# A change to a kernel

A Trainium2 kernel in Tile. Each change is traced through the code before it is run; then its result is given, and at the end why.

## The inputs

From the reference program:

~~~python
D_MODEL = 2048
BATCH = 1
SEQ = 256
DEPTH = 1
GRID_W = 64
GM_GROUPS = 8
GM_HEAD = 128
GM_WIDTH = GM_GROUPS * GM_HEAD
CHUNK = 128
NA_HEADS = 16
NA_HEAD_DIM = 64
NA_WIDTH = NA_HEADS * NA_HEAD_DIM
NA_KR = 8
NA_KC = 16
N_BRANCH = 2
IN_COLS = 2 * GM_WIDTH + 3 * NA_WIDTH + N_BRANCH * D_MODEL
D_FF = 5504
CONV_W = 3
RMS_EPS = 1e-6
LN_EPS = 1e-5
NEG_INF = -1e30
kernel_name = "hybrid_gmlp_natten_convffn_encoder"
_drawn_inputs = setup_inputs
def setup_inputs(seed: int = 0) -> dict:
    key = jax.random.key(seed)
    ks = jax.random.split(key, 17)
    f32 = jnp.float32
    n = lambda k, s: jax.random.normal(k, s, f32)
    return {
        "x": n(ks[0], (BATCH, SEQ, D_MODEL)),
        "norm_mix": 1.0 + 0.1 * n(ks[1], (DEPTH, D_MODEL)),
        "w_in": n(ks[2], (DEPTH, D_MODEL, IN_COLS)) * D_MODEL ** -0.5,
        "gm_ln_g": 1.0 + 0.1 * n(ks[3], (DEPTH, GM_WIDTH)),
        "gm_ln_b": 0.01 * n(ks[4], (DEPTH, GM_WIDTH)),
        "gm_w_s": n(ks[5], (DEPTH, GM_GROUPS, CHUNK, CHUNK)) * CHUNK ** -0.5,
        "gm_b_s": 1.0 + 0.1 * n(ks[6], (DEPTH, GM_GROUPS, CHUNK)),
        "na_rpb": 0.5 * n(ks[7], (DEPTH, NA_HEADS, 2 * NA_KR - 1, 2 * NA_KC - 1)),
        "w_branch": n(ks[8], (DEPTH, GM_WIDTH + NA_WIDTH, D_MODEL)) * GM_WIDTH ** -0.5,
        "w_out": n(ks[9], (DEPTH, D_MODEL, D_MODEL)) * D_MODEL ** -0.5,
        "norm_ffn": 1.0 + 0.1 * n(ks[10], (DEPTH, D_MODEL)),
        "w_up": n(ks[11], (DEPTH, D_MODEL, 2 * D_FF)) * D_MODEL ** -0.5,
        "conv_k": n(ks[12], (DEPTH, CONV_W, 2 * D_FF)) * CONV_W ** -0.5,
        "conv_b": 0.01 * n(ks[13], (DEPTH, 2 * D_FF)),
        "w_down": n(ks[14], (DEPTH, D_FF, D_MODEL)) * D_FF ** -0.5,
        "norm_final": 1.0 + 0.1 * n(ks[15], (D_MODEL,)),
    }
def setup_inputs(seed=0):
    import zlib
    import numpy as np
    out = dict(_drawn_inputs(seed))
    spreads = {}
    factors = {'gm_ln_b': 8.0, 'conv_b': 8.0}
    for name, (base, spread) in spreads.items():
        noise = np.random.default_rng([zlib.crc32(name.encode()), seed]).standard_normal(out[name].shape)
        drawn = base * np.exp(spread * noise) if base else spread * noise
        out[name] = __import__('jax').numpy.asarray(drawn.astype(out[name].dtype))
    for name, factor in factors.items():
        out[name] = (out[name] * factor).astype(out[name].dtype)
    return out
~~~

## The kernel

This version passes the check below. Parts that the changes do not touch are left out, as marked.

~~~python
from contextlib import ExitStack
import concourse.bass as bass
import concourse.tile as tile
from concourse import mybir
from concourse._compat import with_exitstack
from concourse.masks import make_identity
F32 = mybir.dt.float32
F32R = mybir.dt.float32r
AF = mybir.ActivationFunctionType
OP = mybir.AluOpType
AX = mybir.AxisListType
PSUM = bass.MemoryType.PSUM
T = 256
D = 2048
NT = T // 128
KD = D // 128
GMW = 1024
GMG = 8
HEADS = 16
NAW = 1024
DFF = 5504
NF = DFF // 128
IN_COLS = 2 * GMW + 3 * NAW + 2 * D
U0, V0, Q0, K0, VA0, GA0, GB0 = 0, 1024, 2048, 3072, 4096, 5120, 7168
RPB_R, RPB_C = 15, 31
NEG = -1e30
ROWS = T // 64
NBLK = 4
WIN = 32
WIN0 = (0, 8, 24, 32)
UNION = 40
HPG = 4
RUN = (ROWS - 1) * RPB_C + WIN
RMS_EPS = 1e-6
LN_EPS = 1e-5
LOAD_AHEAD = 5
SPLIT_AHEAD = 3
WAKE = 14
V_QUADS, V_ORDER = ((5,), (0, 1, 6, 7, 8, 9, 10, 11, 12, 13, 2, 3, 4, 5, 14, 15))
VA_QUADS, VA_ORDER = ((2, 4, 6), (6, 7, 0, 1, 2, 3, 10, 11, 4, 5, 14, 15, 12, 13, 8, 9))
X_TURN = ((0, 0), (3, 1), (4, 2), (5, 3), (1, 4), (2, 5), (6, 6), (7, 9))
SPLIT_TO = (2, 4, 4, 7, 8, 8, 11, 12, 12)
STATS_AT, NORM_AT, LN_AT, LATE_AT, ATTN_AT = ((7, 8, 10, 11, 13, 14, 15, 16), 17, 31, 33, 2)
LOAD_ROWS, LOAD_WS, LOAD_LN, LOAD_LATE = ((8, 11, 14, 17), 30, (24, 26, 28), 20)
GELU_AT = (21, 18)
X_SUMS = ((1, 5, 6), (2, 12, 13), (6, 18, 19))
GATE_KEPT, GATE_MADE = (1, 2, 6), 4
# ... lines 48 to 56 stand in the diff
DOWN_PAIRS = (3, 5, 7, 9, 10, 12, 14, 16, 17, 19)
DOWN_QUADS = (DOWN_PAIRS, (2, 4, 6, 8, 9, 11, 13, 14, 16, 18))
@with_exitstack
def trunk_kernel(ctx, tc, x, x_t, vecs, w_in, ln_g, ln_b, w_st, b_s, rpb, w_branch, w_out, w_up, w_down,
                 norm_final, out):
    nc = tc.nc
    ctx.enter_context(tc.manual_schedule())
    def pool(name, side="left", bufs=1, space=None):
        kw = {} if space is None else {"space": space}
        st = ExitStack()
        p = st.enter_context(tc.tile_pool(name=name, bufs=bufs, side=side, reuse_waits="tile", **kw))
        return p, st
    def keep(name, side="left", bufs=1, space=None):
        p, st = pool(name, side, bufs, space)
        ctx.push(st)
        return p
    psum = keep("psum", bufs=8, space=PSUM)
    const = keep("const")
    wpool = keep("weights")
    tmp = keep("tmp")
    hpool = keep("hT")
    ypool, y_st = pool("yT", "right")
    junk = tmp.tile([128, 512], F32, name="junk")
    def bank():
        return psum.tile([128, 512], F32, name="bank")
    pieces = []
    def plan(src, row0, nk, blocks):
        first = len(pieces)
        for k in range(0, nk, 2):
            pieces.append((src, row0 + k * 128, min(2, nk - k), blocks, 128 * src.shape[-1]))
        return first
    def plan_wide(src, row0, order, c0):
        first = len(pieces)
        for k in order:
# ... lines 91 to 97 stand in the diff
        while n_loaded[0] < min(n, len(pieces)):
            i = n_loaded[0]
            n_loaded[0] += 1
            if i in preload:
# ... lines 102 to 107 stand in the diff
                for k in range(kn):
                    nc.sync.dma_start(w[:, k, :cn], src[r0:r0 + 128, c0 + k * step:c0 + k * step + cn])
            elif nb == 1:
                nc.sync.dma_start(
                    w[:, :kn, :cn],
                    bass.AP(tensor=src.tensor, offset=src.offset + r0 * ld + c0,
                            ap=[[ld, 128], [step, kn], [1, cn]]))
            else:
                for b in range(nb):
                    nc.sync.dma_start(
                        w[:, :kn, b * cn:(b + 1) * cn],
                        bass.AP(tensor=src.tensor, offset=src.offset + r0 * ld + c0 + b * cs,
                                ap=[[ld, 128], [step, kn], [1, cn]]))
            raw[i] = w
            if i in whole:
                whole[i] = w
    def split_to(n):
        while n_split[0] < min(n, len(pieces)):
            i = n_split[0]
            n_split[0] += 1
            src, r0, kn, (c0, cn, nb, cs), step = pieces[i]
            w = raw.pop(i)
            h = wpool.tile([128, 2, 512], F32R, name="whi", bufs=SPLIT_AHEAD + 1)
            l = wpool.tile([128, 2, 512], F32R, name="wlo", bufs=SPLIT_AHEAD + 1)
            m = cn * nb
            def part(k):
                nc.scalar.activation(h[:, k, :m], w[:, k, :m], AF.Copy)
                nc.vector.tensor_sub(l[:, k, :m], w[:, k, :m], h[:, k, :m].bitcast(F32))
            if i in units:
                part(slice(0, units[i]))
            elif i == 1:
                part(slice(0, 1))
                part(slice(1, 2))
            elif i:
                part(slice(0, kn))
            else:
                part(slice(0, 1))
                x_split(1)
                part(slice(1, 2))
            split_t[i] = (h, l)
    tasks = {}
    preload = {}
    def at(i, f):
        tasks.setdefault(i, []).append(f)
    cur = [0]
    def run_tasks(i):
# ... lines 154 to 164 left out
    def natural(src, row0, nk, c0, cn, acts, done):
        n0 = plan(src, row0, nk, (c0, cn, 1, 0))
        return ("nat", n0, nk, cn, acts, done)
    def stationary(src, row0, nk, c0, cn, nb, cs, acts, done):
        n0 = plan(src, row0, nk, (c0, cn, nb, cs))
        return ("ws", n0, nk, cn * nb, acts, done)
    def spread_products(g, ps, i, h, l):
        kind, n0, nk, m, acts, done = g
        k0 = 2 * (i - n0)
        def high(k):
            for b, p in enumerate(ps):
                nc.tensor.matmul(p, h[:, k - k0, b * 128:(b + 1) * 128], acts(k), start=k == 0, stop=k == nk - 1)
        def low(k):
            for b, p in enumerate(ps):
                nc.tensor.matmul(p[:, :T], l[:, k - k0, b * 128:(b + 1) * 128], acts(k)[:, 0, :],
                                 start=False, stop=False)
        last = k0 + 2 >= nk
        for k in range(k0, min(k0 + 2, nk)):
            if k < nk - 1:
                high(k)
            lows.append(lambda k=k: low(k))
        if len(lows) == 4 or last:
            while lows:
                lows.pop(0)()
        if last:
            high(nk - 1)
    def products(g, ps, i, b, h, l):
        kind, n0, nk, m, acts, done = g
        k0 = 2 * (i - n0)
        for kk in range(min(2, nk - k0)):
            k = k0 + kk
            a = acts(k)
            st, sp = k == 0, k == nk - 1
            p = ps[b][:, :m]
            xh = a[:, 0, b * 128:(b + 1) * 128]
            xl = a[:, 1, b * 128:(b + 1) * 128]
            nc.tensor.matmul(p, xh, h[:, kk, :m], start=st, stop=False)
            nc.tensor.matmul(p, xl, h[:, kk, :m], start=False, stop=False)
            nc.tensor.matmul(p, xh, l[:, kk, :m], start=False, stop=sp)
    lows = []
    def run_group(g, by_block=0):
        kind, n0, nk, m, acts, done = g
        nblk = NT if kind == "nat" else m // 128
        n1 = n0 + (nk + 1) // 2
        ps = None
        for i in range(n0, n1 - by_block):
            begin(i)
            h, l = split_t.pop(i)
            if ps is None:
                ps = [bank() for _ in range(nblk)]
            if kind == "ws":
                spread_products(g, ps, i, h, l)
                continue
            for b in range(nblk):
                products(g, ps, i, b, h, l)
        if not by_block:
            done(ps, n1)
            return
        for b in range(nblk):
            for i in range(n1 - by_block, n1):
                if b == 0:
# ... lines 226 to 245 stand in the diff
    def sum_acts_at(i, j, box, pair, room, name, early=False):
        at(i, lambda: act_sums(pair(), box, room, early))
        at(j, lambda: act_sums_split(box, room, name))
    def triple(p, x, h, l, st, sp):
        xh, xl = x
        nc.tensor.matmul(p, xh, h, start=st, stop=False)
        nc.tensor.matmul(p, xl, h, start=False, stop=False)
        nc.tensor.matmul(p, xh, l, start=False, stop=sp)
    def act_blocks(w, a11, a21, a12, a22):
        s3, n1, p2, s4 = (w[:, n * 128:(n + 1) * 128] for n in range(4))
        nc.vector.tensor_sub(s3, a11, a21)
        nc.vector.tensor_sub(n1, a22, a21)
        nc.vector.tensor_add(p2, n1, a11)
        nc.vector.tensor_sub(s4, a12, p2)
    def act_sums(a, box, room, early):
        w = room("f", F32)
        f = w[:, 0].rearrange("p (k t) -> p k t", k=2)
        if early:
            for kk in range(2):
                nc.scalar.activation(f[:, kk], xr[:, 2 * a + kk], AF.Copy, scale=gmix[:, 2 * a + kk:2 * a + kk + 1])
        else:
            nc.vector.tensor_add(f, a[:, :, 0, :].bitcast(F32), a[:, :, 1, :].bitcast(F32))
        act_blocks(w[:, 1], *(f[:, k, t * 128:(t + 1) * 128] for k in range(2) for t in range(2)))
        box["w"] = w
    def act_sums_split(box, room, name):
        w = box.pop("w")
        o = room(name, F32R)
        nc.scalar.activation(o[:, 0], w[:, 1], AF.Copy)
        nc.vector.tensor_sub(o[:, 1], w[:, 1], o[:, 0].bitcast(F32))
        box["s"], box["tile"] = sums_of(o), o
    def sums_of(o):
        return [(o[:, 0, n * 128:(n + 1) * 128], o[:, 1, n * 128:(n + 1) * 128]) for n in range(4)]
    def weight_sums(i, box, room):
        r0, r1 = whole.pop(i), whole.pop(i + 1)
        t13, t24 = room("t13", F32), room("t24", F32)
        nc.vector.tensor_add(t13[:, 0], r0[:, 0], r0[:, 1])
        nc.vector.tensor_add(t24[:, 1], t13[:, 0], r1[:, 1])
        nc.vector.tensor_add(t13[:, 1], r0[:, 1], r1[:, 1])
        nc.vector.tensor_add(t24[:, 0], r1[:, 0], t24[:, 1])
        box["w"] = (t13, t24)
    def weight_sums_split(box, room):
        u = []
        for name, t in zip(("13", "24"), box.pop("w")):
            h, l = room("h" + name, F32R), room("l" + name, F32R)
# ... lines 290 to 295 stand in the diff
        kind, n0, order, acts, quads, boxes, done = g
        n1 = n0 + len(order)
        P = C = None
        begun = set()
        def first(t, c):
            new = (t, c) not in begun
            begun.add((t, c))
            return new
        def x_of(k, t):
            a = acts(k)
            return a[:, 0, t * 128:(t + 1) * 128], a[:, 1, t * 128:(t + 1) * 128]
        def plain(i, t, c):
            h, l = split_t[i]
            triple(C[t][c], x_of(order[i - n0], t), h[:, c], l[:, c], first(t, c), i == n1 - 1)
        for i in range(n0, n1 - tail):
            begin(i)
            q, r = divmod(i - n0, 2)
            if C is None:
                c = [bank() for _ in range(4)]
                C = [c[:2], c[2:]]
            if q not in quads:
                for t, c in ((0, 0), (0, 1), (1, 0), (1, 1)) if i > 1 else ((0, 0), (1, 0), (0, 1), (1, 1)):
                    plain(i, t, c)
                split_t.pop(i)
                continue
            st, sp = q == quads[0], q == quads[-1]
            k, k1 = order[2 * q:2 * q + 2]
            if r == 0:
                if st:
                    P = [bank() for _ in range(4)]
                (h0, l0), (h1, l1) = split_t[i], split_t[i + 1]
                triple(P[0], x_of(k, 0), h0[:, 0], l0[:, 0], st, sp)
                triple(C[0][0], x_of(k1, 0), h1[:, 0], l1[:, 0], first(0, 0), False)
                triple(C[0][1], boxes[q]["acts"]["s"][3], h1[:, 1], l1[:, 1], first(0, 1), False)
                split_t.pop(i)
                split_t.pop(i + 1)
                continue
            S, W = boxes[q]["acts"]["s"], boxes[q]["t"]
            triple(P[1], S[1], *W[1], st, sp)
            triple(P[3], S[0], *W[3], st, sp)
            triple(P[2], S[2], *W[2], st, sp)
            triple(C[1][0], x_of(k1, 1), *W[4], first(1, 0), False)
            if sp:
                done[0](P, i)
        if not tail:
            done[1](C, n1)
            return
        for t in range(NT):
            for c in range(2):
# ... lines 345 to 348 left out
                done[1](C, t, c)
# ... lines 350 to 360 left out
    def load_x(c0, n):
        nc.sync.dma_start(xs[:, :, c0:c0 + n],
                          bass.AP(tensor=x.tensor, offset=x.offset + c0, ap=[[D, 128], [128 * D, NT], [1, n]]))
# ... lines 364 to 382 left out
    def keep_awake(n):
        for _ in range(n):
            nc.tensor.transpose(wake[:, :128], ident, ident)
    keep_awake(WAKE)
    def root(name, ssum, n, eps):
        a, r, s = (const.tile([128, ssum.shape[-1]], F32, name=f"{name}_{c}") for c in "ars")
        nc.vector.tensor_scalar(a, ssum, 1.0 / n, float(eps), op0=OP.mult, op1=OP.add)
# ... lines 390 to 393 left out
    def inverse(a, r, s):
# ... lines 395 to 397 left out
        nc.vector.tensor_scalar(s, s, -0.5, 1.5, op0=OP.mult, op1=OP.add)
        nc.vector.tensor_mul(r, r, s)
        return r
    def bcast_cols(r):
# ... lines 402 to 406 left out
        nc.scalar.activation(rb, p[:, :T], AF.Copy)
        return rb
    def split_pair(p, dsts, gs):
        for kk in range(2):
            nc.scalar.activation(dsts[kk][:, 0, :], p[:, kk * T:(kk + 1) * T], AF.Copy,
# ... lines 412 to 418 left out
    def split_plain(p, dst):
        nc.scalar.activation(dst[:, 0, :], p, AF.Copy)
        nc.vector.tensor_sub(dst[:, 1, :], p, dst[:, 0, :].bitcast(F32))
# ... lines 422 to 426 left out
    for c in range(KD // 2):
        xT += new_pair(hpool, f"h{c}")
    x_pairs = [pair_of[hpool, f"h{c}"] for c in range(KD // 2)]
    def x_split(k):
        a, g = xT[k], gmix[:, k:k + 1]
        if k:
            nc.scalar.activation(a[:, 0, :], xr[:, k], AF.Copy, scale=g)
# ... lines 434 to 440 left out
    first_rooms = ("t13", "t24", "h13", "h24", "l13", "l24", "s0", "s1", "s2")
    def first_room(name, dt):
        return ypool.tile([128, 2, 512], dt, name=f"y{first_rooms.index('t13' if name == 'f' else name)}")
# ... lines 444 to 450 left out
    def post_sums(P, x, spare):
        p1, p5, p6, p7 = P
        (x11, x12), (x21, x22) = x
        nc.scalar.activation(x11, p1, AF.Copy)
        nc.vector.tensor_sub(spare, x11, p6)
        nc.vector.tensor_add(x12, p5, spare)
        nc.vector.tensor_add(x21, p7, spare)
# ... lines 458 to 477 left out
    def ln_stats():
# ... lines 479 to 481 left out
        s4 = const.tile([128, NT, 2], F32, name="vs4")
# ... lines 483 to 485 left out
        box = {}
        def squares(t):
            for c in range(2):
                nc.scalar.activation(junk, gm_pool["v"][t][:, c * 512:(c + 1) * 512], AF.Square,
                                     bias=nm[:, t:t + 1], accum_out=s4[:, t, c:c + 1])
        def scale():
            nc.vector.tensor_add(s2, s4[:, :, 0], s4[:, :, 1])
            box["r"] = rstd("ln", s2, GMW, LN_EPS)
            nc.vector.tensor_mul(nr, nm, box["r"])
        def normal(t):
            v = gm_pool["v"][t]
            nc.scalar.activation(v, v, AF.Identity, scale=box["r"][:, t:t + 1], bias=nr[:, t:t + 1])
# ... lines 498 to 507 left out
    def ev_u(j):
        def done(ps, i):
# ... lines 510 to 521 left out
        return done
    def combine(ps):
        outs = []
        bs = []
        for p in ps:
            t = tmp.tile([128, T], F32, name="tb", bufs=3)
            nc.scalar.activation(t, p[:, T:], AF.Copy)
            a = tmp.tile([128, T], F32, name="ta", bufs=6)
            nc.vector.tensor_add(a, p[:, :T], t)
            outs.append(a)
# ... lines 532 to 546 left out
    at_pool = {}
    def ev_va_sums(P, i):
        def go():
            va = at_pool["va"] = [first_room(n, F32) for n in ("t13", "t24")]
            at_pool["va4"] = [[v[:, c] for c in range(2)] for v in va]
            post_sums(P, at_pool["va4"], junk)
        at(i + 1, go)
    def ev_va(ps, i):
        add_sums(ps, at_pool["va4"])
        va = at_pool["va"]
        def scale():
            for t in range(NT):
                nc.scalar.activation(va[t], va[t], AF.Copy, scale=st1["r"][:, t:t + 1])
        def windows(r):
            for b in range(NBLK):
                c0 = (r % 2) * 64 + WIN0[b]
                nc.gpsimd.dma_start(at_pool["v"][r * WIN:(r + 1) * WIN, b, :],
                                    va[r // 2][c0:c0 + WIN].rearrange("p a b -> p (a b)"))
# ... lines 565 to 572 left out
    def ev_qk(j):
        def done(ps, i):
            a = combine(ps)
            rows_of = (slice(0, 64), slice(64, 128))
            def spread(b):
                A = at_pool["p"]
                q, k, hp = a[b], a[2 + b], 2 * j + b
                KL = at_pool["kl"]
# ... lines 581 to 583 left out
                for s in range(2):
# ... lines 585 to 587 left out
                    nc.scalar.activation(packed(qs[own]), in_blocks(q[own]), AF.Copy)
                    nc.scalar.activation(ks[own], k[own], AF.Copy)
                    nc.scalar.activation(ks[oth], k[own], AF.Copy)
                    nc.vector.tensor_sub(packed(qs[oth]), in_blocks(q[own]), packed(qs[own]).bitcast(F32))
                    nc.vector.tensor_sub(KL[s][own], k[own], ks[own].bitcast(F32))
                    Q.append(qs)
                    K.append(ks)
                at_pool["qk", hp] = (Q, K, KL)
# ... lines 596 to 598 left out
        return done
    def bias_start(i, g):
        A = at_pool["p"]
        runs = []
        def load(b, r):
            t, half = divmod(b, 2)
            if b % 2 == 0 and r == 0:
                runs.append(A.tile([128, HPG, 128], F32, name=f"run{t}"))
            nc.gpsimd.dma_start(
                runs[t][half * 64 + r:half * 64 + 64:ROWS, :, :RUN],
                bass.AP(tensor=rpb.tensor,
                        offset=rpb.offset + (g * HPG * RPB_R + ROWS + r) * RPB_C + WIN0[b] - 16 * b,
                        ap=[[1, 16], [RPB_R * RPB_C, HPG], [1, RUN]]))
        def keep_window(b):
            t, half = divmod(b, 2)
            own = slice(half * 64, (half + 1) * 64)
            bias = at_pool["bias", g][own, t]
# ... lines 616 to 620 left out
            def select(dst, src, n, side):
                sign, base, k0, k1 = side
                nc.gpsimd.affine_select(out=dst[:, :, k0:k1], in_=src[:, :, k0:k1] if src is dst else src,
                                        pattern=[[0, n], [4 * sign, k1 - k0]], compare_op=OP.is_ge, fill=NEG,
                                        base=base + 4 * sign * k0, channel_multiplier=sign)
            for h in range(HPG):
                run = runs[t][own, h]
                select(bias[:, h].rearrange("p (i k) -> p i k", k=WIN),
                       bass.AP(tensor=run.tensor, offset=run.offset, ap=[run.ap[0], [RPB_C, ROWS], [1, WIN]]),
# ... lines 630 to 632 left out
        def mask(t):
            if t == 0:
                at_pool["bias", g] = A.tile([128, NT, HPG, 128], F32, name="bias")
            for b in (2 * t, 2 * t + 1):
                keep_window(b)
        for n in range(NBLK * ROWS):
            at(i + n // 4, lambda n=n: load(*divmod(n, ROWS)))
        for t in range(NT):
            at(i + 6 + t, lambda t=t: mask(t))
    def attend(hp, i):
        A = at_pool["p"]
        box = {}
        def scores():
            Q, K, KL = at_pool.pop(("qk", hp))
            pp = [bank() for _ in range(2)]
            for s in range(2):
                for t in range(NT):
                    o = pp[s][:, t * ROWS * UNION:(t + 1) * ROWS * UNION].rearrange("p (r c) -> p r c", r=ROWS)
                    c, k0 = slice(t * 128, (t + 1) * 128), WIN0[2 * t]
                    for n, k in enumerate((K[s], KL[s])):
# ... lines 653 to 655 left out
            bias = at_pool["bias", 2 * hp // HPG]
            for s in range(2):
                for half in range(2):
                    own = slice(half * 64, (half + 1) * 64)
                    v = pp[s][own, :NT * ROWS * UNION].rearrange("p (t r c) -> p t r c", t=NT, c=UNION)
                    nc.vector.scalar_tensor_tensor(
                        sc[own, s].rearrange("p t (r c) -> p t r c", c=WIN), v[:, :, :, half * 8:half * 8 + WIN], 0.125,
                        bias[own, :, (2 * hp + s) % HPG].rearrange("p t (r c) -> p t r c", c=WIN),
                        op0=OP.mult, op1=OP.add)
# ... lines 665 to 667 left out
            box.update(p=sc, mx=mx, sm=sm)
            if hp % 2 and hp < HEADS // 2 - 1:
                bias_start(cur[0] + 1, hp // 2 + 1)
        def soft():
            sc, mx, sm = box["p"], box["mx"], box["sm"]
# ... lines 673 to 677 left out
        def weigh():
            sc, sm = box["p"], box["sm"]
# ... lines 680 to 682 left out
        def turn():
            sc = box["p"]
# ... lines 685 to 690 left out
            nc.scalar.activation(pT.rearrange("p a b c -> p (a b c)"), pp, AF.Copy)
            box["pT"] = pT
        def apply():
            pT = box["pT"]
            pp = bank()
            for b in range(NBLK):
                for s in range(2):
                    h, q = 2 * hp + s, (b % 2) * 64
                    nc.tensor.matmul(pp[s * 64:(s + 1) * 64, b * 64:(b + 1) * 64],
                                     at_pool["v"][:, b, h * 64:(h + 1) * 64], pT[:, s, b // 2, q:q + 64],
                                     start=True, stop=True, skip_group_check=True)
            at_pool["done"] = at_pool.get("done", 0) + 1
            y = yT[GMG + hp]
            nc.scalar.activation(in_blocks(y[:, 0, :]), packed(pp[:, :T]), AF.Copy)
# ... lines 705 to 710 left out
    mg = {}
    def gate_tile(br):
        mg["t", br] = mg["p"].tile([128, NT, 1024], F32, name=f"g{br}")
    def ev_gate(br, j):
        def done(ps, i):
            if j == 0:
                gate_tile(br)
            g = mg[br, j] = mg["t", br][:, :, j * 512:(j + 1) * 512]
            for t in range(NT):
                nc.scalar.activation(g[:, t, :], ps[t], AF.Sigmoid, scale=st1["r"][:, t:t + 1])
        return done
    def ev_gate_sums(br):
        def done(P, i):
            def go():
                gate_tile(br)
                mg["x", br] = [[mg["t", br][:, t, c * 512:(c + 1) * 512] for c in range(2)] for t in range(NT)]
                post_sums(P, mg["x", br], junk)
            at(i + 1, go)
        return done
    def ev_gate_wide(br):
        def done(ps, i):
            g = mg["t", br]
            add_sums(ps, mg["x", br])
# ... lines 734 to 737 left out
            for c in range(2):
                mg[br, 2 + c] = g[:, :, c * 512:(c + 1) * 512]
        return done
    def ev_branch(br, j):
        def done(ps, i):
            g = mg[br, j]
            for t in range(NT):
                nc.vector.tensor_mul(g[:, t, :], ps[t], g[:, t, :])
            if br == 1:
                for t in range(NT):
                    nc.vector.tensor_add(g[:, t, :], g[:, t, :], mg[0, j][:, t, :])
                at(i + 1 if j == 3 else g_gw[1][1] + 2 if j == 1 else i + 2, lambda: turn_m(j))
        return done
    def open_m(half):
        p, mg["m_st", half] = pool(f"mT{half}")
        for c in range(half * 4, half * 4 + 4):
            mg["mT"] += new_pair(p, f"m{c}")
            mg["pairs"].append(pair_of[p, f"m{c}"])
    mg["mT"], mg["pairs"] = [], []
    def turn_m(j):
        g = mg[1, j]
        for k2 in range(2):
# ... lines 760 to 766 left out
            split_pair(p, mg["mT"][k:k + 2], None)
    rs = {}
    def ev_sums(j, room):
        def done(P, i):
            x2 = rs["x2"]
            p1, p5, p6, p7 = P
            x11, x12, x21, x22 = (x2[:, t, c * 512:(c + 1) * 512] for t in range(2) for c in (j, j + 1))
            m = {}
            def first_half():
                ab, cd = room("t13", F32), room("t24", F32)
                m["v"], m["u3"], m["w"] = cd[:, 0], cd[:, 1], ab[:, 0]
                nc.scalar.activation(ab[:, 0], p1, AF.Copy)
                nc.vector.tensor_add(x11, p1, x11)
                nc.vector.tensor_sub(ab[:, 1], ab[:, 0], p6)
                nc.vector.tensor_add(m["v"], p5, ab[:, 1])
                nc.vector.tensor_add(m["u3"], p7, ab[:, 1])
                nc.vector.tensor_add(m["w"], p5, m["u3"])
            def second_half():
                nc.vector.tensor_sub(x12, x12, m["v"])
                nc.vector.tensor_add(x21, x21, m["u3"])
                nc.vector.tensor_sub(x22, x22, m["w"])
            at(i + 1, first_half)
            at(i + 2, second_half)
        return done
    def load_residual(j):
        nc.gpsimd.dma_start(rs["x2"][:, :, j * 512:(j + 1) * 512],
                            bass.AP(tensor=x.tensor, offset=x.offset + j * 512,
                                    ap=[[D, 128], [128 * D, NT], [1, 512]]))
    def ev_out(g):
        def done(ps, i):
            x2 = rs["x2"]
            for t in range(NT):
                for c in range(2):
                    v = x2[:, t, (2 * g + c) * 512:(2 * g + c + 1) * 512]
                    nc.vector.tensor_add(v, ps[t][c], v)
            def squares(j):
                for t in range(NT):
                    nc.scalar.activation(junk, x2[:, t, j * 512:(j + 1) * 512], AF.Square,
                                         accum_out=rs["ss"][:, t, j:j + 1])
            for c in range(2):
                at(i + TURN_X2[g] + c, lambda j=2 * g + c: turn_x2(j))
                at(i + 3 + c, lambda j=2 * g + c: squares(j))
            if g == 1:
                at(i + 5, norm2)
        return done
    def norm2():
        s = const.tile([128, NT], F32, name="ss2")
        nc.vector.tensor_reduce(s, rs["ss"], axis=AX.X, op=OP.add)
        r = rstd("n2", s, D, RMS_EPS)
        at(cur[0] + 3, lambda: rs.__setitem__("rb", bcast_cols(r)))
    def turn_x2(j):
        x2 = rs["x2"]
        for k2 in range(2):
# ... lines 820 to 826 left out
            rs["h", k], rs["h", k + 1] = new_pair(hpool, f"h{k // 2}")
            split_pair(p, (rs["h", k], rs["h", k + 1]), gffn[:, k:k + 2])
    ff = {}
    def ev_up(f0, nb):
        def done(ps, i):
# ... lines 832 to 834 left out
            for p in ps:
                t = tmp.tile([128, T], F32, name="tb", bufs=3)
                nc.scalar.activation(t, p[:, T:], AF.Copy)
                u = tmp.tile([128, T], F32, name="ta", bufs=6)
                nc.vector.tensor_add(u, p[:, :T], t)
                a.append(u)
            def conv(b):
                c = []
                for u, ch in ((a[b], f0 + b), (a[n + b], NF + f0 + b)):
# ... lines 844 to 846 left out
                    c.append((u, v, ch))
                for u, v, ch in c:
                    nc.vector.scalar_tensor_tensor(v[:, 1:], u[:, :T - 1], ck[:, 0, ch:ch + 1], v[:, 1:],
                                                   op0=OP.mult, op1=OP.add)
                    nc.vector.scalar_tensor_tensor(v[:, :T - 1], u[:, 1:], ck[:, 2, ch:ch + 1], v[:, :T - 1],
                                                   op0=OP.mult, op1=OP.add)
                at(cur[0] + 1, lambda: gate(b, c[0][1], c[1][1]))
            def gate(b, g, v):
# ... lines 855 to 858 left out
                if b and f0 // 2 in ff["kept"]:
                    at(cur[0] + 2, sums)
                    at(cur[0] + 3, sums_split)
            def sums():
# ... lines 863 to 871 left out
        return done
# ... lines 873 to 883 left out
    def ev_down(ps, i):
# ... lines 885 to 890 left out
        def columns(j):
            for t in range(NT):
                scale_columns(t, j)
            at(cur[0] + 3, fin["load"])
# ... lines 895 to 897 left out
    def finish_start():
        fin["part"] = const.tile([128, NT], F32, name="part")
        nc.vector.tensor_reduce(fin["part"], fin["ss"][:, :, 0:2], axis=AX.X, op=OP.add)
        nc.vector.tensor_scalar(fin["part"], fin["part"], 1.0 / D, RMS_EPS, op0=OP.mult, op1=OP.add)
    def finish(ps, t, c):
# ... lines 903 to 905 left out
        if c == 0:
            fin["y", t] = hpool.tile([128, 2, 512], F32, name=f"h{t}")
        y = fin["y", t]
        nc.vector.tensor_mul(y[:, c], x2[:, t, 1024 + c * 512:1536 + c * 512], fin["g", 2 + c])
        if c == 0:
# ... lines 911 to 913 left out
            nc.vector.tensor_scalar(pt, fin["ss"][:, t, 2:3], 1.0 / D, fin["part"][:, t:t + 1], op0=OP.mult, op1=OP.add)
# ... lines 915 to 918 left out
        nc.vector.tensor_scalar(a, ss, 1.0 / D, pt, op0=OP.mult, op1=OP.add)
        nc.vector.reciprocal(r, q)
        nc.vector.scalar_tensor_tensor(e, r, r, a, op0=OP.mult, op1=OP.mult)
        nc.vector.tensor_scalar(e, e, -0.5, 1.5, op0=OP.mult, op1=OP.add)
        nc.vector.tensor_mul(both, r, e)
        def write():
            v = x2[:, t]
            o = out[0, t * 128:(t + 1) * 128]
            for u, w in ((v[:, :768], v[:, :768]), (y[:, 1], v[:, 1536:])):
                nc.vector.tensor_scalar(w, u, r, e, op0=OP.mult, op1=OP.mult)
            for u, w in ((y[:, 0], v[:, 1024:1536]), (v[:, 768:1024], v[:, 768:1024])):
                nc.scalar.activation(w, u, AF.Copy, scale=both)
            nc.sync.dma_start(o[:, :768], v[:, :768])
            nc.sync.dma_start(o[:, 1536:], v[:, 1536:])
            nc.scalar.dma_start(o[:, 768:1536], v[:, 768:1536])
        if t:
            write()
        else:
            fin["out"] = write
    w_in2 = w_in[0]
    w_br, w_o, w_u, w_d = w_branch[0], w_out[0], w_up[0], w_down[0]
    xt = lambda k: xT[k]
    s_room = {}
    def sums_room(name, dt):
        return s_room["p"].tile([128, 2, 512], dt, name=name)
    xsq = const.tile([128, NT, 4], F32)
    def x_root():
        s = const.tile([128, NT], F32, name="ss1")
        nc.vector.tensor_reduce(s, xsq, axis=AX.X, op=OP.add)
        st1["root"] = root("n1", s, D, RMS_EPS)
    def x_norm():
        st1["r"] = inverse(*st1["root"])
    at(NORM_AT, x_root)
    first_sums = {2 * q: {} for q, _, _ in X_SUMS}
    g_v = wide(w_in2, 0, V_ORDER, V0, xt, V_QUADS, first_room, (ev_v_sums, ev_v), first_sums)
    g_va = wide(w_in2, 0, VA_ORDER, VA0, xt, VA_QUADS, first_room, (ev_va_sums, ev_va), first_sums)
    for n, (q, i, j) in enumerate(X_SUMS):
        sum_acts_at(i, j, first_sums[2 * q], lambda q=q: q,
                    lambda name, dt, i=i: first_room("s2" if name == "f" and i < 16 else name, dt), f"s{n}", True)
    g_u = [stationary(w_in2, 0, KD, U0 + j * 512, 512, 1, 0, xt, ev_u(j)) for j in range(2)]
    def g_qk(j):
        return stationary(w_in2, 0, KD, Q0 + j * 256, 256, 2, K0 - Q0, xt, ev_qk(j))
    def g_gate(br, j):
        return natural(w_in2, 0, KD, (GA0, GB0)[br] + j * 512, 512, xt, ev_gate(br, j))
    def g_branch(br, j):
        return natural(w_br, br * 1024, 8, j * 512, 512, lambda k: yT[br * 8 + k], ev_branch(br, j))
    g_at = [g_qk(0), g_gate(0, 0), g_qk(1), g_gate(1, 0), g_qk(2), g_gate(0, 1), g_qk(3), g_gate(1, 1),
            g_branch(0, 0), g_branch(0, 1)]
    g_m = [g_branch(1, 0), g_branch(1, 1)]
    x_sums, m_sums = ({2 * q: {} for q in qs} for qs in (GATE_KEPT + (GATE_MADE,), OUT_PAIRS))
# ... lines 969 to 977 stand in the diff
    def kept_sums(n, q):
        o = sums_room(f"s{n}", F32R)
        nc.gpsimd.dma_start(o.bitcast(F32), x_kept[q])
        x_sums[2 * q]["s"] = sums_of(o)
    for n, q in enumerate(GATE_KEPT):
        at(KEEP_AT[n], lambda q=q: keep_sums(q))
# ... lines 984 to 992 stand in the diff
        g_up.append(stationary(w_u, 0, KD, f * 128, nb * 128, 2, DFF, lambda k: rs["h", k], ev_up(f, nb)))
    h_room = {n: f"h{i}" for i, n in enumerate(("t13", "t24", "h13", "h24", "l13", "l24", "s0", "s1"))}
    def down_room(name, dt):
        return hpool.tile([128, 2, 512], dt, name=h_room[name])
    def both_rooms(name, dt):
        n = ff[name] = ff.get(name, -1) + 1
        return (ff["twice"] if n % 2 else hpool).tile([128, 2, 512], dt, name=h_room[name])
    def stored(pair, box):
        n = ff["turn"] = ff.get("turn", -1) + 1
        o = down_room(f"s{n % 2}", F32R)
        nc.gpsimd.dma_start(o.bitcast(F32), ff["kept"][pair])
        box["s"] = sums_of(o)
    def down_order(g):
        free = [p for p in range(NF // 2) if p not in DOWN_PAIRS]
        kept = list(DOWN_PAIRS)
        pairs = [(kept if q in DOWN_QUADS[g] else free).pop(0) for q in range(NF // 2)]
        return tuple(2 * p + kk for p in pairs for kk in range(2)) + (NF - 1,)
    g_dn = [wide(w_d, 0, down_order(g), g * 1024, lambda k: ff["a"][k], DOWN_QUADS[g], down_room,
                 (ev_sums(2 * g, down_room), ev_down if g == 0 else finish), stored=stored, split_room=both_rooms) for g in range(2)]
    ff["kept"] = {p: dram.tile([128, 2, 512], F32, name=f"sums{p}") for p in DOWN_PAIRS}
    first_chunk = X_TURN[1][0]
    preload[2] = [lambda: load_xt(2 * first_chunk, 1)]
    preload[3] = [lambda: load_xt(2 * first_chunk + 1, 1)]
    for n, (c, _) in enumerate(X_TURN[2:]):
        preload.setdefault(n + 4, []).append(lambda c=c: load_xt(2 * c, 2))
    for n, i in enumerate(LOAD_ROWS):
        preload.setdefault(i, []).append(lambda n=n: load_x(512 * n, 512))
    at(0, lambda: x_split(0))
    at(0, lambda: split_to(1))
    at(1, lambda: x_split(2 * first_chunk))
    at(1, lambda: split_to(3))
    at(1, lambda: x_split(2 * first_chunk + 1))
    for c, i in X_TURN[2:]:
        at(i, lambda c=c: x_chunk(c))
    def x_stats(c, t):
        nc.scalar.activation(junk, xs[:, t, c * 512:(c + 1) * 512], AF.Square, accum_out=xsq[:, t, c:c + 1])
    for n, i in enumerate(STATS_AT):
        at(i, lambda n=n: x_stats(*divmod(n, 2)))
    at(NORM_AT, x_norm)
    at(LATE_AT, lambda: st1.__setitem__("rb", bcast_cols(st1["r"])))
    G, G_st = pool("gmlp", "right")
    gm_pool["p"] = G
    gm_pool["wsT"] = G.tile([128, GMG, 128], F32, name="wsT")
    gm_pool["g"] = G.tile([128, GMW], F32, name="lng")
    gm_pool["b"] = G.tile([128, GMW], F32, name="lnb")
    gm_pool["bs"] = G.tile([128, GMG, 128], F32, name="bsb")
    preload[LOAD_WS] = [load_ws]
    for n, (dst, src) in enumerate(((gm_pool["g"], ln_g), (gm_pool["b"], ln_b),
                                    (gm_pool["bs"].rearrange("p a b -> p (a b)"), b_s))):
        preload[LOAD_LN[n]] = [lambda dst=dst, src=src: nc.sync.dma_start(
            dst, bass.AP(tensor=src.tensor, offset=src.offset, ap=[[0, 128], [1, GMW]]))]
    preload.setdefault(LOAD_LATE, []).append(load_late)
    def open_attn():
        xin_st.close()
        A, at_pool["st"] = pool("attn")
        at_pool["p"] = A
        at_pool["kl"] = [A.tile([128, T], F32R, name=f"kl{s}") for s in range(2)]
        for s in range(2):
# ... lines 1051 to 1056 stand in the diff
    for g in g_u:
        run_group(g)
    run_group(g_at[0])
    G_st.close()
    mg["p"], mg_st = pool("merge", "right")
    for g in g_at[1:]:
# ... lines 1063 to 1068 stand in the diff
    for g in g_m[1:]:
        run_group(g)
    for g in g_gw:
        run_wide(g)
    s_st.close()
    open_m(1)
    s_room["p"], s_room["st"] = pool("sums")
    for g in g_m2:
        run_group(g)
    rs["ss"] = const.tile([128, NT, 4], F32, name="ss_2")
    def open_x2():
        mg_st.close()
        y_st.close()
        xp, xp_st = pool("x2", "right")
        ctx.push(xp_st)
        rs["x2"] = xp.tile([128, NT, D], F32, name="x2")
        for j in range(4):
            load_residual(j)
    at(g_o[0][1] + 2, open_x2)
    for g in g_o:
        run_wide(g)
    s_room["st"].close()
    for half in (1, 0):
        mg["m_st", half].close()
    fa, fa_st = pool("act")
    ctx.push(fa_st)
    ff["ap"] = [fa.tile([128, min(2, NF - k), 2, T], F32R, name=f"a{k // 2}") for k in range(0, NF, 2)]
    ff["a"] = [ff["ap"][k // 2][:, k % 2] for k in range(NF)]
    ff["more"], more_st = pool("more")
    fc = {}
    def open_conv():
        ff["p"], fc["st"] = pool("conv", "right")
    at(g_up[0][1] + 3, open_conv)
    for g in g_up:
        run_group(g)
    def open_twice():
        more_st.close()
        ff["twice"], twice_st = pool("twice")
        ctx.push(twice_st)
    at(g_dn[0][1] + 3, open_twice)
    def open_fin():
        fc["st"].close()
        fin["p"], fin_st = pool("fin", "right")
        ctx.push(fin_st)
        for _ in range(2):
            load_fin()
    fin["ss"] = const.tile([128, NT, 4], F32, name="ss_3")
    at(g_dn[0][1] + 6, open_fin)
    def load_fin():
        j = fin["next"] = fin.get("next", -1) + 1
        fin["g", j] = fin["p"].tile([128, 512], F32, name="gfin", bufs=2)
        nc.gpsimd.dma_start(fin["g", j], bass.AP(tensor=norm_final.tensor, offset=norm_final.offset + j * 512,
                                                 ap=[[0, 128], [1, 512]]))
    fin["load"] = load_fin
# ... lines 1123 to 1130 left out
def kernel(**inputs):
# ... lines 1132 to 1140 left out
    laid = dict(inputs)
# ... lines 1142 to 1145 left out
    for name in _INS:
        a = _np.ascontiguousarray(laid[name])
        arrays[f"in_{name}_dram"] = a
        args.append(nc.dram_tensor(f"in_{name}_dram", a.shape, _mybir.dt.from_np(a.dtype), kind="ExternalInput").ap())
    for i, (shape, dtype) in enumerate(_OUTS):
        dt = _mybir.dt.from_np(_np.dtype(dtype))
        args.append(nc.dram_tensor(f"out_{i}_dram", shape, dt, kind="ExternalOutput").ap())
# ... lines 1153 to 1157 left out
~~~

## The check

Each version is built for the chip and then run in the instruction-level simulator with its race detector on. The run must end, and the outputs must be finite and agree with the reference within bounds. A version can fail by a data race, a semaphore race, a deadlock, NaN or inf, wrong values, a read of memory that it has not written, or a refusal by the build. The simulator fills memory that was never written with NaN and refuses most reads of bytes that still belong to an earlier tile. Tile gives a tile its slot at its first write; tiles of one tag take their slots in the order in which the code first writes them, while other ready work may be reordered; a deadlock over slots is found when the kernel is built.

## Change 1, to the kernel above

~~~diff
--- before.py
+++ after.py
@@ -48,9 +48,11 @@
 GATE_QUADS = ((0, 2, 4, 6), (2, 4, 6))
 GATE_ORDER = ((2, 3, 0, 1, 4, 5, 6, 7, 12, 13, 10, 11, 8, 9, 14, 15), (0, 1, 6, 7, 2, 3, 10, 11, 4, 5, 14, 15, 12, 13, 8, 9))
 KEEP_AT = (22, 25, 29)
-OUT_PAIRS = (0, 1, 2)
-OUT_QUADS = ((1, 3, 5), (1, 3, 5))
-OUT_ORDER = ((6, 7, 0, 1, 8, 9, 2, 3, 10, 11, 4, 5, 12, 13, 14, 15),) * 2
+OUT_PAIRS = (0, 1, 2, 3)
+OUT_SUMS = (1, 3, 6, 9)
+OUT_QUADS = ((1, 2, 3, 5),) * 2
+OUT_ORDER = ((10, 11, 0, 1, 6, 7, 2, 3, 8, 9, 4, 5, 12, 13, 14, 15),) * 2
+OUT_SPLIT = (3,)
 TURN_X2 = (13, 1)
 Y_GAP = 224
 PAD = 16
@@ -91,7 +93,7 @@
             pieces.append((src, row0 + k * 128, 2, (c0, 512, 1, 0), 512))
         return first
     raw, split_t = {}, {}
-    whole, units = {}, {}
+    whole, units, halved = {}, {}, set()
     n_loaded = [0]
     n_split = [0]
     def load_to(n):
@@ -102,6 +104,8 @@
                 for f in preload[i]:
                     f()
             src, r0, kn, (c0, cn, nb, cs), step = pieces[i]
+            if i in halved:
+                kn = 1
             w = wpool.tile([128, 2, 512], F32, name="wraw", bufs=LOAD_AHEAD)
             ld = src.shape[-1]
             if i == 0:
@@ -226,20 +230,25 @@
                     begin(i)
                 products(g, ps, i, b, *split_t[i])
             done(ps, b)
-    def wide(src, row0, order, c0, acts, quads, room, done, sums=None, stored=None, split_room=None):
+    def wide(src, row0, order, c0, acts, quads, room, done, sums=None, stored=None, split_room=None, split=None):
         n0 = plan_wide(src, row0, order, c0)
         boxes = {}
         for q in quads:
             i = n0 + 2 * q
             own = split_room or room
-            whole[i] = whole[i + 1] = None
+            k = order[2 * q]
             units[i], units[i + 1] = 1, 2
             b = boxes[q] = {}
             if stored:
                 b["acts"] = {}
-                at(i - 4, lambda b=b, k=order[2 * q]: stored(k // 2, b["acts"]))
+                at(i - 4, lambda b=b, k=k: stored(k // 2, b["acts"]))
             else:
-                b["acts"] = sums[order[2 * q]]
+                b["acts"] = sums[k]
+            if split and k // 2 in OUT_SPLIT:
+                halved.add(i)
+                at(i - 6, lambda b=b, k=k: split(k // 2, b))
+                continue
+            whole[i] = whole[i + 1] = None
             at(i - 3, lambda i=i, b=b: weight_sums(i, b, room))
             at(i - 2, lambda b=b, own=own: weight_sums_split(b, own))
         return ("wide", n0, order, acts, quads, boxes, done)
@@ -290,6 +299,8 @@
             nc.scalar.activation(h, t, AF.Copy)
             nc.vector.tensor_sub(l, t, h.bitcast(F32))
             u.append((h, l))
+        split_sums(box, u)
+    def split_sums(box, u):
         box["t"] = {1: [x[:, 0] for x in u[0]], 3: [x[:, 1] for x in u[0]],
                     2: [x[:, 1] for x in u[1]], 4: [x[:, 0] for x in u[1]]}
     def run_wide(g, tail=0):
@@ -969,9 +980,50 @@
     g_gw = [wide(w_in2, 0, GATE_ORDER[br], (GA0, GB0)[br] + 1024, xt, GATE_QUADS[br], sums_room,
                  (ev_gate_sums(br), ev_gate_wide(br)), x_sums) for br in range(2)]
     g_m2 = [g_branch(br, j) for j in (2, 3) for br in range(2)]
+    out_room = dict(zip(("s3", "h13", "l13", "h24", "l24"), (0, 4, 5, 6, 7)))
+    def spare(name, dt):
+        return hpool.tile([128, 2, 512], dt, name=f"h{out_room[name]}")
+    def split_read(g):
+        def read(pair, box):
+            u = []
+            for n in ("13", "24"):
+                u.append([spare(p + n, F32R) for p in "hl"])
+                for t, src in zip(u[-1], t_kept[pair, g][n]):
+                    nc.gpsimd.dma_start(t.bitcast(F32), src)
+            split_sums(box, u)
+        return read
+    def split_ahead(pair, g, i):
+        box = {}
+        def load():
+            w = box["w"] = at_pool["jobs"].tile([128, 4, 512], F32, name="tw")
+            ld = w_o.shape[-1]
+            nc.gpsimd.dma_start(w, bass.AP(tensor=w_o.tensor, offset=w_o.offset + pair * 256 * ld + g * 1024,
+                                           ap=[[ld, 128], [128 * ld, 2], [1, 1024]]))
+        def add(d, a, b):
+            w = box["w"]
+            nc.vector.tensor_add(w[:, d], w[:, a], w[:, b])
+        def split(c):
+            w = box["w"][:, c:c + 2]
+            h = box["h"] = at_pool["jobs"].tile([128, 2, 512], F32R, name="th")
+            nc.scalar.activation(h, w, AF.Copy)
+            nc.vector.tensor_sub(w.bitcast(F32R), w, h.bitcast(F32))
+        def write(c, n):
+            for dst, v in zip(t_kept[pair, g][n], (box["h"].bitcast(F32), box["w"][:, c:c + 2])):
+                nc.gpsimd.dma_start(dst, v)
+        at(i, load)
+        for n, (d, a, b) in enumerate(((0, 0, 1), (1, 1, 3), (3, 0, 3), (2, 2, 3))):
+            at(i + 6 + n, lambda d=d, a=a, b=b: add(d, a, b))
+        for n, c, name in ((10, 0, "13"), (13, 2, "24")):
+            at(i + n, lambda c=c: split(c))
+            at(i + n + 1, lambda c=c, name=name: write(c, name))
     g_o = [wide(w_o, 0, OUT_ORDER[g], g * 1024, lambda k: mg["mT"][k], OUT_QUADS[g], sums_room,
-                (ev_sums(2 * g, sums_room), ev_out(g)), m_sums) for g in range(2)]
+                (ev_sums(2 * g, sums_room), ev_out(g)), m_sums, split=split_read(g)) for g in range(2)]
     dram = keep("dram", space=bass.MemoryType.DRAM)
+    t_kept = {}
+    for n, (pair, g) in enumerate((pair, g) for g in range(2) for pair in OUT_SPLIT):
+        t_kept[pair, g] = {m: [dram.tile([128, 2, 512], F32, name=f"{h}{m}_{pair}_{g}") for h in "hl"]
+                           for m in ("13", "24")}
+        split_ahead(pair, g, g_at[2 + 2 * n][1])
     x_kept = {q: dram.tile([128, 2, 512], F32, name=f"xsums{q}") for q in GATE_KEPT}
     def keep_sums(q):
         nc.gpsimd.dma_start(x_kept[q], first_sums[2 * q]["tile"].bitcast(F32))
@@ -984,9 +1036,12 @@
         at(g_gw[0][1] - 4 + n, lambda n=n, q=q: kept_sums(n, q))
     sum_acts_at(g_gw[0][1] - 1, g_gw[0][1] + 1, x_sums[2 * GATE_MADE], lambda: x_pairs[GATE_MADE], sums_room, "s3")
     for n, q in enumerate(OUT_PAIRS):
-        i = g_m2[0][1] + 3 + 3 * n
-        sum_acts_at(i, i + 1, m_sums[2 * q], lambda q=q: mg["pairs"][q],
-                    lambda name, dt: sums_room("l24" if name == "f" else name, dt), f"s{n}")
+        i = g_m2[0][1] + OUT_SUMS[n]
+        def sum_room(name, dt):
+            if name == "s3":
+                return spare(name, dt)
+            return sums_room("l24" if name == "f" else name, dt)
+        sum_acts_at(i, i + 1, m_sums[2 * q], lambda q=q: mg["pairs"][q], sum_room, f"s{n}")
     g_up = []
     for f in range(0, NF, 2):
         nb = min(2, NF - f)
@@ -1051,6 +1106,7 @@
             nc.gpsimd.memset(at_pool["kl"][s][(1 - s) * 64:(2 - s) * 64].bitcast(F32), 0.0)
         at_pool["v"] = A.tile([128, NBLK, NAW], F32, name="vw")
         bias_start(g_u[1][1] + 2, 0)
+        at_pool["jobs"], at_pool["jobs_st"] = pool("jobs")
     at(g_u[0][1] + ATTN_AT, open_attn)
     run_wide(g_v)
     run_wide(g_va)
@@ -1063,6 +1119,7 @@
         run_group(g)
     run_group(g_m[0])
     assert at_pool["done"] == HEADS // 2
+    at_pool["jobs_st"].close()
     at_pool["st"].close()
     open_m(0)
     s_room["p"], s_st = pool("sums")
~~~

### Trace

1. The hunks in order.
   - Constants: OUT_PAIRS gains pair 3. OUT_SUMS, OUT_SPLIT, OUT_QUADS and OUT_ORDER change.
   - `halved` set is added. `load_to` uses `kn = 1` for its members.
   - `wide` gains `split`, which replaces both weight-sum tasks by a read at `i - 6`.
   - `split_sums` is factored out.
   - `spare` uses hpool tags h0, h4 to h7. `split_ahead` uses pool "jobs" (`tw`, `th`) and writes eight DRAM tiles.
   - Activation sums move to offsets 1, 3, 6, 9, with s3 in h0.
   - "jobs" opens after "attn" and closes before it.

2. Order and keys. Pairs by q are 5, 0, 3, 1, 4, 2, 6, 7. The quads 1, 2, 3, 5 are pairs 0, 3, 1, 2. `sums[k]` is asked for 0, 6, 2, 4, and `m_sums` has the keys 0, 2, 4, 6. All 16 row blocks occur once. The new quads keep first 1 and last 5, so `P` still opens at q=1 and closes at q=5, with four C banks and four P banks, eight in all.

3. Is a halved piece read beyond its half? Pair 3 is q=2, pieces S+4 and S+5, where S is the group start. `halved.add(i)` takes S+4 only. The load fills `w[:, :1, :512]`, and `units[i]` is 1, so `part(slice(0, 1))` reads just that. At r == 0 the code reads `h0[:, 0], l0[:, 0]`, then `h1[:, 0]` and `h1[:, 1]`. Piece S+5 loads both halves and has `units` 2. The missing half is never read. `whole` has no entry for either piece and `weight_sums` is not scheduled for them, so no pop fails.

4. Algebra of the job. The load puts row block 6 in slots 0 and 1, row block 7 in slots 2 and 3. The offset is 3·256·ld + g·1024, rows 768 to 1023, and columns match `c0 = g * 1024`. The adds run in order:
   - slot 0 = r00 + r01, as `t13[:, 0]`;
   - slot 1 = r01 + r11, as `t13[:, 1]`;
   - slot 3 = slot 0 + r11, as `t24[:, 1]`;
   - slot 2 = r10 + slot 3, as `t24[:, 0]`.

   Slot 1 is overwritten after slot 0 used it, and slot 3 after slot 1 used it. `split(0)` yields "13" and `split(2)` yields "24", both in the order that `split_sums` indexes. Values agree.

5. Split in place. `th` gets the rounded copy, then `tensor_sub(w.bitcast(F32R), w, h.bitcast(F32))` writes each element over its own input, at identical addresses, so no partial overlap arises of the kind the Trainium skill warns of under "VectorE: DVE Perf Modes". It has two SBUF sources, all starting at partition 0. Both halves leave through DMAs from GpSimd with F32 on both sides, so no cast occurs.

6. Slots of `tw` and `th`, one each. Job 0 starts at J=`g_at[2][1]`. Split 13 is at J+10, its write at J+11, split 24 at J+13, its write at J+14. `box["h"]` is replaced only at J+13, after the J+11 write was issued. The new `th` waits for that DMA, which depends on nothing later. Job 1 starts at `g_at[4][1]`. The two groups between are 8 pieces each, so that is J+16, after J+14. Could a cycle arise? Each release comes from an instruction written earlier, so none is seen. The second job ends at J+30, and the remaining `g_at` groups and `g_m[0]` run before `jobs_st.close()`.

7. Pool stack. "jobs" opens on the left straight after "attn", and "merge" goes right. The close order is jobs, then attn. `open_attn` runs at `g_u[0][1] + 2`, well before J. The growth is 8 KiB + 4 KiB per partition. Weights take 52 KiB, h tags 32, y tags 36, merge 16, vw 16, bias 4 and runs 4. Several attention and const tiles are in left-out lines, so the total cannot be formed. This stays a risk.

8. DMA shape. The destination `w` is [128, 4, 512] and the source pattern is [128, 2, 1024]. Both hold 2048 elements per partition in the same linear order, so the bytes land right if accepted. Whether the builder demands equal shapes is not shown. Elsewhere the code rearranges to equal shapes, as for `va`. This remains open as a build risk, with no printed rule deciding it.

9. Spare tags. The read for g=0 runs at S0-2, in the last `g_m2` group. The h4 to h7 tiles held xT pairs, last read by `g_gw`, which ended before `g_m2`. s3 goes to h0 at `g_m2[0][1] + 10`, also after the gates. The g=0 sums are used at S0+5, and the g=1 read comes at S1-2 = S0+14. Its tiles are used at S1+5. `turn_x2` for columns 0 and 1 claims h0 to h3 at S1+13 and S1+14, after s3's last read at S1+5. Columns 2 and 3 claim h4 to h7 from S1+17. No live tile is displaced.

10. Are the DRAM sums written before they are read? The writes end by J+30, during `g_at`, and the reads come much later. Same-queue order would not suffice, since the Trainium skill says in "DMA: Bandwidth & Descriptors" that a dependent DMA must wait for the first one's semaphore. The DRAM tiles come from a tile pool, so that dependency is tracked and waited on. All eight names are distinct.

11. Activation sums moved earlier. Pair 3 needs mT k=6, 7, written by `turn_m(1)` at `g_gw[1][1] + 2`, before `g_m2`. Pairs 0 and 1 come from `turn_m(0)`, earlier still. `open_m(0)` makes pairs 0 to 3, and the second "sums" pool opens before `g_m2` runs. The shared temporary l24 is filled at 1, 3, 6, 9 and drained at 2, 4, 7, 10, so uses do not cross. `sum_room` captures no loop variable.

12. Neighbouring quads. q=1 uses its h13 and other sums at S+3. The q=3 `weight_sums` is at S+3 and its split at S+4, so the rooms are rewritten after those readers are issued, and Tile orders each slot. q=2 keeps its sums in hpool, so it does not add a generation there. The q=3 raw pieces are held for `weight_sums` until S+3, the same distance as for q=3 before.

13. Weighing. No data, slot or index fault was found. The riskiest new access is the read into h4 to h7 at S0-2, closed by the end of `g_gw` before `g_m2`. What remains is the unequal DMA shape and the 12 KiB of growth, both build matters that the printed lines do not decide. The forecast is a pass, with a build refusal as the next likely result.

Verdict before the run: it passes the check (chance of passing: 71 in 100).

### Result

The version passed the check.

## Why change 1 passed

A near version deadlocked:

~~~text
DeadlockException: Deadlock detected!
Tile bank_5912 (needed by I-5913, InstMatmult from kernel.py::835) is waiting for a slot of tag 'bank' (without tag= or offset=, a tile's tag is its name) of pool 'psum' (bufs=8); all of that tag's slots are held by bank_5643, bank_5644, bank_5645, bank_5646, bank_5683, bank_5684, bank_5685, bank_5686.
Tile wraw_6118 (needed by I-6119, InstDMACopy from kernel.py::121) is waiting for a slot of tag 'wraw' (without tag= or offset=, a tile's tag is its name) of pool 'weights' (bufs=5); all of that tag's slots are held by wraw_5905, wraw_5944, wraw_5991, wraw_6048, wraw_6067.
[cut]
~~~

From that version to this one (the hunks that bear on the fault; 4 others are left out):

~~~diff
--- before.py
+++ after.py
@@ -49,9 +49,9 @@
 GATE_ORDER = ((2, 3, 0, 1, 4, 5, 6, 7, 12, 13, 10, 11, 8, 9, 14, 15), (0, 1, 6, 7, 2, 3, 10, 11, 4, 5, 14, 15, 12, 13, 8, 9))
 KEEP_AT = (22, 25, 29)
-OUT_PAIRS = (0, 1, 2, 3, 4)
-OUT_SUMS = (3, 6, 9, 12, 24)
-OUT_QUADS = ((1, 2, 3, 5, 6),) * 2
-OUT_ORDER = ((10, 11, 0, 1, 6, 7, 2, 3, 12, 13, 4, 5, 8, 9, 14, 15),) * 2
-OUT_SPLIT = (3, 4)
+OUT_PAIRS = (0, 1, 2, 3)
+OUT_SUMS = (1, 3, 6, 9)
+OUT_QUADS = ((1, 2, 3, 5),) * 2
+OUT_ORDER = ((10, 11, 0, 1, 6, 7, 2, 3, 8, 9, 4, 5, 12, 13, 14, 15),) * 2
+OUT_SPLIT = (3,)
 TURN_X2 = (13, 1)
 Y_GAP = 224
~~~

Banks were the tight place. From q=1 of a `g_o` group, `C` and `P` hold all eight. `C` lasts to the group's end. `P` is read only in `first_half`, set by `at(i + 1, first_half)`.

`TURN_X2 = (13, 1)` sends `turn_x2(0)` to piece 13 of the second group (start S1), where it needs a bank. With `OUT_QUADS = ((1, 2, 3, 5),) * 2` the last quad ends at piece 11, so `first_half` is written at S1+12 and its reads free `P` first.

In the near version the last quad is 6. `P` ends at S1+13 and `first_half` comes at S1+14, while `turn_x2(0)` is written at S1+13 before that piece's products. Its TensorE work waits for a bank whose readers are written behind it; for three of the four `P` banks they also need products queued behind it.

The message fits: eight `bank` tiles are held in two runs of four, likely `C` and `P`. The InstMatmult at kernel.py::835, counted through the hunks, falls in the left-out body of `turn_x2`. The `wraw_6118` wait is likely a consequence: its line is the `nb` > 1 load, which `g_up` uses.

The deciding rule comes from the code and the slot rule under "The check": a slot must be freed by work that does not stand behind its waiter.

On a chip. No chip run of this version is shown, and a pass in the simulator leaves that open.

The trace in hindsight. The recounts hold: eight banks, J+16, J+30, reads at S0-2 and S0+14, l24 drained at 2, 4, 7 and 10.

No step named the deciding risk. Step 2 counted eight banks and noted that the last quad stays 5, which keeps the margin of the kernel before the change, but it did not compare the piece that frees `P` with `turn_x2`. Step 9 placed `turn_x2` at S1+13 but checked only its h tags. Step 6 asked about a cycle only for `tw` and `th`.

Step 7 rested on left-out lines, and step 8 left the unequal DMA shape open. The build accepted both.

To carry over. When a change moves the last quad of a group that holds all PSUM banks, recount the piece at which the evacuating task frees them against every task inside that group that asks for a bank. Here that means comparing last quad end + 1 with `TURN_X2`.
